# A change to a kernel

A Trainium2 kernel in Tile. Each change is traced through the code before it is run; then its result is given, and at the end why.

## The inputs

From the reference program:

~~~python
D_MODEL = 1024
BATCH = 1
SEQ = 256
DEPTH = 1
N_META = 16
RET_HEADS = 8
RET_QK_DIM = 128
RET_V_DIM = 128
RET_CHUNK = 128
ROPE_BASE = 10000.0
LRU_WIDTH = D_MODEL
LRU_BLOCKS = 4
LRU_BLOCK = LRU_WIDTH // LRU_BLOCKS
CONV_WIDTH = 4
LRU_C = 8.0
FFN_HIDDEN = ((8 * D_MODEL // 3 + 255) // 256) * 256
RET_QK = RET_HEADS * RET_QK_DIM
RET_V = RET_HEADS * RET_V_DIM
IN_COLS = 2 * RET_QK + 2 * RET_V + 2 * LRU_WIDTH + 2 * D_MODEL
NORM_EPS = 1e-6
CHUNK = 64
D_MIX = D_MODEL
D_MLSTM = D_MIX // 2
N_MLSTM_HEADS = 4
DH_MLSTM = D_MLSTM // N_MLSTM_HEADS
CONV_W = 4
D_GMLP = D_MIX - D_MLSTM
N_GMLP_GROUPS = 8
DG_GMLP = D_GMLP // N_GMLP_GROUPS
GMLP_BLOCK = 128
D_IN = 4 * D_MLSTM + 2 * N_MLSTM_HEADS + 2 * D_GMLP
N_EXPERT_GROUPS = 4
EXPERTS_PER_GROUP = 8
N_EXPERTS = N_EXPERT_GROUPS * EXPERTS_PER_GROUP
TOP_K = 2
D_FF_EXPERT = 512
MOE_BLOCK = 128
EPS = 1e-6
_drawn_inputs = setup_inputs
def setup_inputs(seed=0):
    out = dict(first_inputs(seed))
    for name, value in second_inputs(seed + 1).items():
        if name != "x":
            out[name + "_2"] = value
    return out
def setup_inputs(seed=0):
    import zlib
    import numpy as np
    out = dict(_drawn_inputs(seed))
    spreads = {}
    factors = {'lru_ba': 64.0,
     'lru_bx': 44.841,
     'b_igate_2': 64.0,
     'g_mlstm_out_2': 12.014,
     'g_gmlp_v_2': 49.28,
     'b_spatial_2': 64.0,
     'g_gmlp_out_2': 11.611,
     'b_router_group_2': 48.812,
     'b_router_expert_2': 24.703,
     'final_g_2': 8.382,
     'ffn_norm_w': 2.741,
     'norm2_g_2': 7.123}
    for name, (base, spread) in spreads.items():
        noise = np.random.default_rng([zlib.crc32(name.encode()), seed]).standard_normal(out[name].shape)
        drawn = base * np.exp(spread * noise) if base else spread * noise
        out[name] = __import__('jax').numpy.asarray(drawn.astype(out[name].dtype))
    for name, factor in factors.items():
        out[name] = (out[name] * factor).astype(out[name].dtype)
    return out
~~~

## The kernel

This version passes the check below. Parts that the changes do not touch are left out, as marked.

~~~python
import math
from collections import deque
from contextlib import ExitStack
import numpy as np
import concourse.bass as bass
import concourse.tile as tile
from concourse import mybir
from concourse.bass import ds
F32 = mybir.dt.float32
F32R = mybir.dt.float32r
BF16 = mybir.dt.bfloat16
I32 = mybir.dt.int32
AF = mybir.ActivationFunctionType
OP = mybir.AluOpType
AX = mybir.AxisListType
PSUM = bass.MemoryType.PSUM
D = 1024
T = 256
NM = 16
TT = T + NM
H = 8
FFN = 2816
NF = FFN // 128
NE = 32
EPS = 1e-6
RING = 5
NHI = 4
NLO = 3
RING2 = 3
NSTAT = 1
NDYN = NE - NSTAT
NDENSE = 3
NLEAD = 4
NPRE = 6
NPOOL = 12
DPR = [0, 2, 1, 1, 1, 1, 0, 0, 0, 0, 0, 0, 2, 2, 2, 2, 3, 3]
HK = [(0, 2), (2, 1), (2, 3)]
BIG = 16384.0
_VT = {}
_o = 0
for _n, _w in (("mixw", 8), ("convw", 32), ("convb", 8), ("ba", 8), ("bx", 8), ("lam", 8), ("ffnw", 8),
               ("finw", 8), ("n1g", 8), ("convqk", 32), ("bsp", 8), ("bif", 1), ("n2gc", 8), ("gy", 8), ("gk", 24), ("gt", 16),
               ("eps", 1), ("one", 1), ("slot", 16), ("km", 1), ("ka", 1)):
    _VT[_n] = _o
    _o += _w
NVT = _o
_RW = {"gv": (0, 512), "fing": (512, 1024), "brt": (1536, 36), "n2g": (1572, 1024)}
IOW = 400
def slot_blocks():
    by = {1: [], 2: [], 4: []}
    p = NDENSE
    while p < NDYN:
        cap = 512 // (p + 1)
        e = 1 if cap > 64 else 2 if cap > 32 else 4
        by[e].append((list(range(p, min(p + e, NDYN))), 128 // e))
        p += e
    assert [len(by[e]) for e in (1, 2, 4)] == [4, 4, 4]
    s, d, q = by[1], by[2], by[4]
    return [[q[0]], [d[0], s[0]], [q[1]], [d[1], s[1]], [d[2], s[2]], [d[3], s[3]], [q[3], q[2]]]
def slot_groups():
    return [g for b in slot_blocks() for g in b]
def build(tc, h, out, dbg=None, stop=None):
    nc = tc.nc
    ctx = ExitStack()
    with ctx:
        _build(tc, nc, h, out, ctx, dbg, stop)
def _build(tc, nc, h, out, ctx, dbg, stop):
    ctx.enter_context(tc.manual_schedule())
    V, S, G, PE, SP = nc.vector, nc.scalar, nc.gpsimd, nc.tensor, nc.sync
    P0 = ctx.enter_context(tc.tile_pool(name="p0", bufs=1))
    ring = ctx.enter_context(tc.tile_pool(name="ring", bufs=RING))
    splitp = ctx.enter_context(tc.tile_pool(name="split", bufs=1))
    ps1 = ctx.enter_context(tc.tile_pool(name="ps1", bufs=1, space=PSUM))
    def ps_mm():
        return ps1.tile([128, 512], F32, name="mm", bufs=4)
    def ps_sa():
        return ps1.tile([128, 512], F32, name="sa", bufs=2)
    def ps_tp():
        return ps1.tile([128, 512], F32, name="tp", bufs=2)
    VT = P0.tile([128, NVT], F32, name="VT")
    CS = P0.tile([128, 256], F32, name="CS")
    XS = P0.tile([128, 8, TT], F32, name="XS")
    H1 = P0.tile([128, 8, TT], F32, name="H1")
    FR = [P0.tile([128, 8, TT], F32R, name=f"FR{i}") for i in range(4)]
    ones = P0.tile([128, 128], F32, name="ones")
    ssA = P0.tile([128, T], F32, name="ssA")
    ssB = P0.tile([128, T], F32, name="ssB")
    ident = CS[:, 0:128]
    tri = CS[:, 128:256]
    def vt(name, i=0, n=1):
        c = _VT[name] + i
        return VT[:, c:c + n]
    nch = h["wd"].shape[0]
    raws = {}
    st = {"ld": 0}
    def load_to(n):
        while st["ld"] < min(n, nch):
            i = st["ld"]
            t = ring.tile([128, 2048], F32, name="raw")
            SP.dma_start(t, h["wd"][i])
            raws[i] = t
            st["ld"] += 1
    his, los = {}, {}
    def half(u):
        return raws[u // 2][:, (u % 2) * 1024:(u % 2) * 1024 + 1024]
    def split_hi(u):
        if u in his or u >= 2 * nch:
            return
        load_to(u // 2 + RING)
        his[u] = splitp.tile([128, 1024], F32R, name="whi", bufs=NHI)
        S.activation(his[u], half(u), AF.Copy)
    def split_lo(u):
        if u in los or u >= 2 * nch:
            return
        los[u] = splitp.tile([128, 1024], F32R, name="wlo", bufs=NLO)
        V.tensor_tensor(los[u], half(u), his[u].bitcast(F32), op=OP.subtract)
    side = []
    done = set()
    tags = set()
    def chain(*fns, tag=None, after=()):
        assert tag not in tags
        tags.add(tag)
        side.append((deque(fns), tag, after))
    def step(c):
        c[0].popleft()()
        if not c[0]:
            side.remove(c)
            if c[1]:
                done.add(c[1])
    def advance(n):
        for c in [c for c in side if done.issuperset(c[2])][:n]:
            step(c)
    def need(tag):
        while tag not in done:
            step(next(c for c in side if done.issuperset(c[2])))
    late = []
    cur = {"u": 0}
    def run_late(upto):
        while late and late[0][0] <= upto:
            late.pop(0)[2]()
    def flush(tag=None):
        while late and (tag is None or any(x[1] == tag for x in late)):
            late.pop(0)[2]()
    def unit(mm, stages=(), n=1, before=None, tag=None):
        u = cur["u"]
        cur["u"] += 1
        for i in range(u, u + NHI):
            split_hi(i)
            if i < u + NLO:
                split_lo(i)
        if before:
            before()
        mm(his.pop(u), los.pop(u))
        run_late(u)
        for i, f in enumerate(stages):
            late.append((u + 1 + i, tag, f))
        late.sort(key=lambda x: x[0])
        advance(n)
    def mm3(o, whi, wlo, xhi, xlo, start, stop, flip=False):
        ops = [(whi, xhi), (whi, xlo), (wlo, xhi)]
        for i, (a, b) in enumerate(ops):
            if flip:
                a, b = b, a
            PE.matmul(o, a, b, start=start and i == 0, stop=stop and i == 2)
    UH, UL, CH, CL = FR
    S.dma_start(VT, h["vt"])
    raws[0] = ring.tile([128, 2048], F32, name="raw")
    st["ld"] = 1
    SP.dma_start(raws[0][:, 0:1024], h["wd"][0, :, 0:1024])
    S.dma_start(XS[:, 0:2], h["xt"][:, 0:2])
    V.memset(ones, 1.0)
    S.activation(ssB[:, 0:128], ones, AF.Copy)
    for k in range(2, 8, 2):
        SP.dma_start(XS[:, k:k + 2], h["xt"][:, k:k + 2])
    SP.dma_start(raws[0][:, 1024:2048], h["wd"][0, :, 1024:2048])
    pax = ExitStack()
    ctx.enter_context(pax)
    PA = pax.enter_context(tc.tile_pool(name="pa", bufs=1, side="right"))
    COS = PA.tile([128, TT], F32, name="COS")
    SIN = PA.tile([128, TT], F32, name="SIN")
    RST = PA.tile([128, TT], F32, name="RST")
    SP.dma_start(COS, h["rope"][0])
    SP.dma_start(SIN, h["rope"][1])
    SP.dma_start(CS, h["cs"])
    LIN = PA.tile([128, 8, TT + 3], F32, name="LIN")
    C = PA.tile([128, 8, TT], F32, name="C")
    K = PA.tile([128, 8, TT], F32, name="K")
    Q = PA.tile([128, 8, T], F32, name="Q")
    VV = PA.tile([128, 2, D], F32, name="VV")
    VM = PA.tile([NM, D], F32, name="VM")
    I = PA.tile([128, 8, TT], F32, name="I")
    GR = PA.tile([128, 8, T], F32, name="GR")
    O = PA.tile([128, 8, TT], F32, name="O")
    R = XS
    sq = O
    ssum = PA.tile([128, TT], F32, name="rot", bufs=2)
    V.memset(LIN[:, :, 0:3], 0.0)
    split_hi(0)
    split_lo(0)
    for k in range(8):
        S.activation(UH[:, k], XS[:, k], AF.Copy, scale=vt("mixw", k))
        V.scalar_tensor_tensor(UL[:, k], XS[:, k], vt("mixw", k), UH[:, k].bitcast(F32), OP.mult, OP.subtract)
    split_hi(1)
    split_lo(1)
    S.activation(sq, XS, AF.Square)
    V.tensor_reduce(ssum, sq.rearrange("p k t -> p t k"), AX.X, OP.add)
    def first_norm():
        p = ps_sa()
        PE.matmul(p[:, :TT], ones, ssum, start=True, stop=True)
        S.activation(RST, p[:, :TT], AF.Sqrt, scale=1.0 / D, bias=vt("eps"))
# ... lines 211 to 220 stand in the diff
        unit(mm, [lambda f=f: f(o["p"]) for f in stages], adv, tag=tag, before=before)
    def proj4(xh, xl, stages, before):
        ps = {}
        for i in range(4):
            def mm(hi, lo, i=i):
                for j in range(2):
                    m = 2 * (i % 2) + j
                    if i < 2:
                        ps[m] = ps_mm()
                    for kk in range(4):
                        k = 4 * (i // 2) + kk
                        b = (4 * j + kk) * 128
                        mm3(ps[m][:, :T], hi[:, b:b + 128], lo[:, b:b + 128], xh[:, k, 0:T], xl[:, k, 0:T],
                            k == 0, k == 7)
            st_ = []
            if i >= 2:
                ms = (2 * (i % 2), 2 * (i % 2) + 1)
                for s in range(max(len(stages[m]) for m in ms)):
                    st_.append(lambda s=s, ms=ms: [stages[m][s](ps[m]) for m in ms if s < len(stages[m])])
            unit(mm, st_, before=before[i // 2] if i % 2 == 0 else None)
    def proj8(xh, xl, stages, before=None, n=1, mid=None):
        ps = {}
        for i in range(8):
            def mm(hi, lo, i=i):
                if i < 4:
                    ps[i] = ps_mm()
                p = ps[i % 4]
                for kk in range(4):
                    if mid and (i, kk) == mid[:2]:
                        mid[2]()
                    k = 4 * (i // 4) + kk
                    for j in range(2):
                        b = (4 * j + kk) * 128
                        for x, (w, z) in enumerate(((hi, xh), (hi, xl), (lo, xh))):
                            PE.matmul(p[:, j * T:j * T + T], w[:, b:b + 128], z[:, k, 0:T],
                                      start=k == 0 and j == 0 and x == 0, stop=k == 7 and x == 2,
                                      skip_group_check=True)
            st_ = [lambda f=f, p=i - 4: f(ps[p]) for f in stages[i - 4]] if i >= 4 else ()
            unit(mm, st_, n, before=(before or {}).get(i), tag=("p8", i - 4) if i >= 4 else None)
    def two(p):
        return p.rearrange("p (j t) -> p j t", j=2)
    def scaled(dst, m, c0, n, off=0):
        def f(p):
            V.tensor_tensor(dst[:, m, off:off + n], p[:, :n], RST[:, c0:c0 + n], op=OP.mult)
        return f
    def rot(dst, m, c0, n):
        o = {}
        def f(p):
            V.tensor_tensor(dst[:, m, 0:n], p[:, :n], COS[:, c0:c0 + n], op=OP.mult)
            t = o["t"] = PA.tile([128, TT], F32, name="rot", bufs=2)
            S.activation(t[0:64, :n], p[64:128, :n], AF.Copy)
            S.activation(t[64:128, :n], p[0:64, :n], AF.Copy)
        def g(p):
            t = o["t"]
            G.tensor_tensor(t[:, :n], t[:, :n], SIN[:, c0:c0 + n], op=OP.mult)
            G.tensor_tensor(dst[:, m, 0:n], dst[:, m, 0:n], t[:, :n], op=OP.add)
        return f, g
    def conv(m):
        def f0():
            S.activation(C[:, m], LIN[:, m, 0:TT], AF.Identity, scale=vt("convw", m), bias=vt("convb", m))
        def f1():
            for j in range(1, 4):
                V.scalar_tensor_tensor(C[:, m], LIN[:, m, j:j + TT], vt("convw", 8 * j + m), C[:, m],
                                       OP.mult, OP.add)
        def f2():
            S.activation(CH[:, m], C[:, m], AF.Copy)
        def f3():
# ... lines 288 to 296 stand in the diff
    def sp_a():
        lam = vt("lam", 0, 8)
        V.scalar_tensor_tensor(spt[0], lam, -1.0, lam, OP.mult, OP.max)
        S.activation(spt[0], spt[0], AF.Exp, scale=-1.0)
    def sp_b():
        a = spt
        V.tensor_scalar(a[1], a[0], 2.0, None, OP.add)
        V.reciprocal(a[1], a[1])
        V.tensor_tensor(a[0], a[0], a[1], op=OP.mult)
        V.tensor_tensor(a[1], a[0], a[0], op=OP.mult)
        V.memset(a[2], 2.0 / 17.0)
        for n in (15, 13, 11, 9, 7, 5, 3, 1):
            V.tensor_tensor(a[2], a[2], a[1], op=OP.mult)
            V.tensor_scalar(a[2], a[2], 2.0 / n, None, OP.add)
        V.tensor_tensor(a[2], a[2], a[0], op=OP.mult)
        V.tensor_scalar(a[3], vt("lam", 0, 8), -1.0, 0.0, OP.mult, OP.max)
        V.tensor_tensor(a[2], a[2], a[3], op=OP.add)
        V.tensor_scalar(sp8, a[2], 8.0, None, OP.mult)
    chain(sp_a, sp_b, tag="sp")
    for m in range(8):
        chain(*conv(m), tag=f"conv{m}")
    def v_evac(m):
        o = {}
        def f(p):
            t = o["t"] = PA.tile([128, TT], F32, name="vt", bufs=2)
            V.tensor_tensor(t, p[:, :TT], RST, op=OP.mult)
        def g(p):
            t = o["t"]
            q = o["q"] = ps_tp()
            PE.transpose(q[:, 0:128], t[:, NM:NM + 128], ident)
            PE.transpose(q[:, 128:256], t[:, NM + 128:], ident)
            PE.transpose(q[0:NM, 256:384], t[:, 0:NM], ident)
        def e(p):
            q = o["q"]
            S.activation(VV[:, :, m * 128:m * 128 + 128], q[:, 0:256].rearrange("p (j e) -> p j e", j=2), AF.Copy)
            S.activation(VM[:, m * 128:m * 128 + 128], q[0:NM, 256:384], AF.Copy)
        return f, g, e
    for m in range(8):
        proj(UH, UL, 0, TT, *v_evac(m), adv=2, tag="qkv")
    for m in range(8):
        proj(UH, UL, 0, TT, *rot(K, m, 0, TT), adv=2, tag="qkv")
    for m in range(8):
        proj(UH, UL, NM, T, *rot(Q, m, NM, T), adv=2, tag="qkv")
    need("conv7")
    flush("qkv")
    def gates(g):
        o = {}
        def mm(hi, lo):
            o["p"] = []
            for i in range(4):
                p = ps_mm() if g % 2 == 0 else ps_sa() if i < 2 else ps_tp()
                o["p"].append(p)
                for k in range(2):
                    b = (i * 2 + k) * 128
                    mm3(p[:, :TT], hi[:, b:b + 128], lo[:, b:b + 128], CH[:, 2 * g + k], CL[:, 2 * g + k],
                        k == 0, k == 1)
        def evac():
            for i in range(4):
                m = 2 * g + i % 2
                S.activation((R if i < 2 else I)[:, m], o["p"][i][:, :TT], AF.Sigmoid,
                             bias=vt("ba" if i < 2 else "bx", m))
        unit(mm, [evac], tag="gates")
    X = H1
    Y = O
    GL = LIN[:, :, 0:T]
    fl = lambda t: t.rearrange("p k t -> p (k t)")
    need("sp")
    for g in range(4):
        gates(g)
    flush("gates")
    def lru1():
        V.tensor_tensor(R, R, sp8.unsqueeze(2).to_broadcast([128, 8, TT]), op=OP.mult)
        G.tensor_tensor(C, C, I, op=OP.mult)
    def lru2():
        S.activation(X, R, AF.Exp, scale=-1.0)
    def lru3():
        S.activation(R, R, AF.Tanh)
    def lru4():
        S.activation(Y, X, AF.Square)
    def lru5():
# ... lines 377 to 381 left out
        V.tensor_tensor(R, R, C, op=OP.mult)
# ... lines 383 to 389 left out
    def ret(hd):
        o = {}
        e = slice(hd * 128, hd * 128 + 128)
        def f0():
            p = o["p"] = ps_sa()
            p2 = o["p2"] = ps_tp()
# ... lines 396 to 414 left out
        def f3():
            p = o["p"]
            junk = PA.tile([128, TT], F32, name="rot", bufs=2)
# ... lines 418 to 424 left out
        V.tensor_tensor(ssq, ssq, gt, op=OP.mult)
        V.tensor_tensor(ssq, ssq, gt, op=OP.mult)
# ... lines 427 to 429 left out
        V.tensor_tensor(rsc, rsc, gt, op=OP.mult)
        o3 = fl(O)[:, 0:2 * D].rearrange("p (a e) -> p a e", e=128)
        V.tensor_tensor(o3, o3, rsc.unsqueeze(2).to_broadcast([128, 16, 128]), op=OP.mult)
    def ret_t(i):
        o = {}
        h2 = slice(2 * i, 2 * i + 2)
        def f0():
            p = o["p"] = ps_tp() if i % 2 else ps_sa()
# ... lines 438 to 445 left out
        def f3():
            V.tensor_tensor(CL[:, h2, 0:T], GR[:, h2], CH[:, h2, 0:T].bitcast(F32), op=OP.subtract)
        return f0, f1, f2, f3
    for m in range(8):
        proj(UH, UL, NM, T, scaled(GL, m, NM, T), adv=1, tag="gl")
# ... lines 451 to 454 left out
    def gelu_b():
        G.tensor_tensor(GL, GL, R[:, :, NM:], op=OP.mult)
# ... lines 457 to 460 left out
    for m in range(8):
        proj(UH, UL, NM, T, scaled(GR, m, NM, T), adv=2, tag="gr")
# ... lines 463 to 469 left out
    for m in range(8):
        proj(UH, UL, NM, T, scaled(GA, m, NM, T), adv=2, tag="ga")
    for m in range(8):
        proj(UH, UL, NM, T, scaled(GB, m, NM, T), adv=3, tag="ga")
# ... lines 474 to 485 left out
    def split_a():
        S.activation(UH[:, :, 0:T], GL, AF.Copy)
    def split_b():
        V.tensor_tensor(UL[:, :, 0:T], GL, UH[:, :, 0:T].bitcast(F32), op=OP.subtract)
# ... lines 490 to 494 left out
    for m in range(8):
        def ev(p, m=m):
            V.tensor_tensor(MIX[:, m], p[:, :T], GA[:, m], op=OP.mult)
        proj(CH, CL, 0, T, ev, tag="mix")
    need("sig")
    flush("mix")
    for m in range(8):
        def ev(p, m=m):
            t = PA.tile([128, TT], F32, name="rot", bufs=2)
# ... lines 504 to 507 left out
        def ev3(p, m=m):
            V.tensor_tensor(CL[:, m, 0:T], MIX[:, m], CH[:, m, 0:T].bitcast(F32), op=OP.subtract)
        proj(UH, UL, 0, T, ev, ev2, ev3, tag=("mix", m))
# ... lines 511 to 519 left out
    def h1_stages(m):
# ... lines 521 to 523 left out
        def ev2(p):
            S.activation(UH[:, m, 0:T], H1[:, m, 0:T], AF.Copy, scale=vt("ffnw", m))
            sf()
        def ev3(p):
            V.scalar_tensor_tensor(UL[:, m, 0:T], H1[:, m, 0:T], vt("ffnw", m), UH[:, m, 0:T].bitcast(F32),
                                   OP.mult, OP.subtract)
# ... lines 530 to 533 left out
    for m in range(4, 8):
        proj(CH, CL, 0, T, *h1_stages(m), tag=("h1", m))
# ... lines 536 to 575 left out
    def ffn_stages(m):
# ... lines 577 to 589 left out
        def u4(p):
            V.tensor_tensor(W2["FL"][:, m], o["u"], W2["FH"][:, m].bitcast(F32), op=OP.subtract)
# ... lines 592 to 597 left out
    proj4(UH, UL, [s0[0], s0[1], s1[0], s1[1]], [None, before_second])
    for m in range(2, NF):
        g_, u_ = ffn_stages(m)
        proj(UH, UL, 0, T, *g_, tag="ff")
        proj(UH, UL, 0, T, *u_, tag="ff")
# ... lines 603 to 606 left out
    def h2_stages(m, p):
# ... lines 608 to 616 left out
        def e3():
            V.scalar_tensor_tensor(WL[:, m, 0:T], HF[:, m, 0:T], vt("n1g", m), WH[:, m, 0:T].bitcast(F32),
                                   OP.mult, OP.subtract)
# ... lines 620 to 625 left out
    for u in range(NF):
        fin = [m for m in range(8) if u * 8 <= m * NF + NF - 1 < u * 8 + 8]
        o = {}
        def mm(hi, lo, u=u):
            for b in range(8):
                m, k = divmod(u * 8 + b, NF)
                if k == 0:
                    cp[m] = ps_mm()
# ... lines 634 to 640 left out
        unit(mm, [lambda i=i, f=stage: f(i) for i in range(3)] if fin else (),
             before=(lambda: flush("ff")) if u == 2 else None, tag=("h2", max(fin)) if fin else None)
# ... lines 643 to 653 left out
    V.tensor_tensor(WIL, W2["WIF"], WIH.bitcast(F32), op=OP.subtract)
    V.tensor_tensor(WSP, WSP, tri.unsqueeze(1).to_broadcast([128, 8, 128]), op=OP.mult)
    G.tensor_tensor(WR, WR, vt("n2gc", 0, 8).unsqueeze(2).to_broadcast([128, 8, 36]), op=OP.mult)
# ... lines 657 to 659 left out
    def open_mix():
# ... lines 661 to 663 left out
        B["E"] = [fl(P0.tile([128, 8, TT], F32, name=f"FR{i}")) for i in range(2)]
# ... lines 665 to 679 left out
        V.tensor_tensor(b, b, a, op=OP.mult)
        S.activation(b, b, AF.Sqrt, scale=1.0 / D, bias=vt("eps"))
        V.reciprocal(b, b)
        V.tensor_tensor(rAB, a, b, op=OP.mult)
# ... lines 684 to 690 left out
    def x1_task(k):
        def f():
            x = HF[:, 2 * k:2 * k + 2, 0:T]
            G.tensor_tensor(x, x, B["RAB"][:, 1].unsqueeze(1).to_broadcast([128, 2, T]), op=OP.mult)
# ... lines 695 to 740 left out
    def if3():
        V.scalar_tensor_tensor(fb, IFB[32:36], 0.0, fa, OP.min, OP.subtract)
        V.tensor_tensor_scan(fc, oz[32:36], fb, 0.0, OP.mult, OP.add)
        V.tensor_copy(GM[:, 0], fc)
        V.tensor_tensor(GM[:, 1], IFB[0:4], GM[:, 0], op=OP.subtract)
# ... lines 746 to 748 left out
    def if4():
        p = fo["q"] = ps_tp()
# ... lines 751 to 782 left out
    def m_s():
        o = {}
        def f0(a):
            for hd in (2 * a, 2 * a + 1):
                p = o[hd] = ps_tp() if a else ps_sa()
# ... lines 788 to 798 left out
    GS = slot_groups()
# ... lines 800 to 873 left out
    def pre_split(nhi, nlo):
# ... lines 875 to 881 left out
        while dn["lo"] < min(nlo, dn["hi"]):
            j, u = halves[dn["lo"]]
            lo = spl[j, u] = splitp.tile([128, 1024], F32R, name="wlo", bufs=NLO)
            (G if dn["lo"] % 2 and dn["lo"] < NPOOL else V).tensor_tensor(lo, raw_cols(place[j], u * 1024, u * 1024 + 1024), sph[j, u].bitcast(F32),
                            op=OP.subtract)
# ... lines 887 to 889 left out
    def rows_proj(xh, xl, *stages, adv=2, tag=None):
        o = {}
        for i in range(4):
            def mm(hi, lo, i=i):
                if i == 0:
                    o["p"] = [ps_mm(), ps_mm()]
                for kk in range(2):
                    k = 2 * i + kk
                    for t in range(2):
                        c = slice(t * 128, t * 128 + 128)
                        mm3(o["p"][t], hi[:, kk * 512:kk * 512 + 512], lo[:, kk * 512:kk * 512 + 512],
                            xh[:, k, c], xl[:, k, c], k == 0, k == 7, flip=True)
            unit(mm, [lambda f=f: f(o["p"]) for f in stages] if i == 3 else (), adv, tag=tag)
# ... lines 903 to 928 left out
    def m_num(t, a):
        o = {}
        def f0():
            p = ps_tp() if a else ps_sa()
# ... lines 933 to 990 left out
    def new_y():
        B["Y"] = [P0.tile([128, 8, TT], F32R, name=f"FR{i}") for i in range(2)]
    def y_t(a):
        o = {}
        def f0():
            for i in range(2):
                p = o[i] = ps_tp()
# ... lines 998 to 1002 left out
        def f1(i):
            YH, YL = B["Y"]
            for j in range(2):
# ... lines 1006 to 1008 left out
                V.scalar_tensor_tensor(YL[:, k, 0:T], p, vt("gy", k), YH[:, k, 0:T].bitcast(F32), OP.mult, OP.subtract)
        return f0, lambda: f1(0), lambda: f1(1)
    ex(1)
    rows_proj(WH, WL, ev_v, adv=4, tag="v")
    ex(2)
    flush("v")
    rows_proj(WH, WL, ev_o, adv=4, tag="o")
# ... lines 1016 to 1021 left out
    rows_proj(WH, WL, ev_vg, adv=2, tag="vg")
# ... lines 1023 to 1029 left out
    rows_proj(WH, WL, ev_ug, adv=4, tag="ug")
# ... lines 1031 to 1049 left out
    def ht_stages(i):
# ... lines 1051 to 1058 left out
        def e3(p):
            for m in (2 * i, 2 * i + 1):
                V.scalar_tensor_tensor(XTL[:, m, 0:T], HT[:, m, 0:T], vt("n2gc", m), XTH[:, m, 0:T].bitcast(F32),
                                       OP.mult, OP.subtract)
# ... lines 1063 to 1065 left out
    def mid_wo():
        run_late(cur["u"] - 1)
# ... lines 1068 to 1072 left out
    def before_wo(i):
        def f():
            ex(RING2 + 2 + i // 2)
            if i == 4:
                need("yg")
                need("x1")
                lg["p"] = ps_tp()
# ... lines 1080 to 1091 left out
    ps_gu, ps_dn, ps_tr, ps_ga = ps_sa, ps_mm, ps_tp, ps_tp
# ... lines 1093 to 1116 left out
        V.tensor_tensor(sqt2[0], sqt2[0], sqt2[2], op=OP.add)
        hs[3][0](lg["h"])
        S.activation(sqt2[3], HT3, AF.Square)
    def l_split():
        for m in range(4, 8):
            S.activation(XTH[:, m, 0:T], HT[:, m, 0:T], AF.Copy, scale=vt("n2gc", m))
        G.tensor_tensor(xt3, HT3, vt("n2gc", 6, 2).unsqueeze(2).to_broadcast([128, 2, T]), op=OP.mult)
        G.tensor_tensor(XTL[:, 6:8, 0:T], xt3, XTH[:, 6:8, 0:T].bitcast(F32), op=OP.subtract)
    def l_split2():
        for m in (4, 5):
            V.scalar_tensor_tensor(XTL[:, m, 0:T], HT[:, m, 0:T], vt("n2gc", m), XTH[:, m, 0:T].bitcast(F32),
                                   OP.mult, OP.subtract)
# ... lines 1129 to 1135 left out
        V.tensor_tensor(dn2, row(ident, 128), bc(rn, 128), op=OP.mult)
# ... lines 1137 to 1162 left out
    def xn_lo(t):
        def f():
            V.tensor_tensor(XNL[:, t], XN[:, t], XNH[:, t].bitcast(F32), op=OP.subtract)
# ... lines 1166 to 1189 left out
    G.tensor_tensor(triB, tri, ident, op=OP.subtract)
    G.memset(onB, 1.0)
# ... lines 1192 to 1210 left out
        V.tensor_tensor(EB, E1, E2, op=OP.add)
    def r_exp():
        V.tensor_tensor(ge[:, :, 0:4], LGg, bc(pg, 4), op=OP.subtract)
        V.tensor_tensor(ge[:, :, 4], p2, p1, op=OP.subtract)
# ... lines 1215 to 1218 left out
        V.tensor_tensor(w1, w1, gs, op=OP.mult)
# ... lines 1220 to 1247 left out
        V.tensor_tensor(kr, kr, key_a, op=OP.add)
# ... lines 1249 to 1252 left out
        V.scalar_tensor_tensor(kr, eq, 1.0, base_r, OP.mult, OP.mult, accum_out=kc[:, 2:3])
# ... lines 1254 to 1271 left out
        V.tensor_tensor(WD, WD, bc(w1, 32), op=OP.mult)
        V.tensor_tensor(tb, row(iota[:, 0:32], 32), bc(q2, 32), op=OP.is_equal)
        V.tensor_tensor(tb, tb, bc(w2, 32), op=OP.mult)
        V.tensor_tensor(WD, WD, tb, op=OP.add)
# ... lines 1276 to 1292 left out
    def r_db():
        for i, x in enumerate((d1, d2)):
            V.tensor_tensor(DB[:, i], bc(x, 8), row(goff[:, 0:16:2], 8), op=OP.subtract)
# ... lines 1296 to 1307 left out
    def dense_half(job, u):
# ... lines 1309 to 1332 left out
        if c < 4:
# ... lines 1334 to 1339 left out
            def e1():
                g = sg[0]
                E = G if place[job] < NPOOL // 2 else V
                E.tensor_tensor(g[:, 0], g[:, 0], g[:, 1], op=OP.mult)
                S.activation(HIH[:, c], g[:, 0], AF.Copy)
                E.tensor_tensor(HIL[:, c], g[:, 0], HIH[:, c].bitcast(F32), op=OP.subtract)
# ... lines 1346 to 1403 left out
    def group_job(g, c):
        ps, R_ = GS[g]
        E = len(ps)
        rows = E * R_
        need(f"gather{g // 2}" if c < 4 else f"prep{g}")
        raw = [raw_of("d", p, c) for p in ps]
# ... lines 1410 to 1441 left out
        def e0():
# ... lines 1443 to 1448 left out
            V.scalar_tensor_tensor(yl[0:rows], p[0:rows], ws[0:rows, 0:1], yh[0:rows].bitcast(F32),
                                   OP.mult, OP.subtract)
# ... lines 1451 to 1458 left out
    def more():
        for i in (2, 3):
            free.append([fl(P0.tile([128, 8, TT], F32, name=f"FR{i}"))[:, 0:2048]])
# ... lines 1462 to 1493 left out
    for w, (what, job, u) in enumerate(work):
# ... lines 1495 to 1518 left out
        t = cur["t"] = cur.get("t", 0) + 1
        run_late(t + 0.5)
        for i, f in enumerate(ev):
            late.append((t + 1 + i + 0.5 * (i > 0), ("h" if c < 4 else "y", kind, x), f))
        late.sort(key=lambda l: l[0])
# ... lines 1524 to 1559 left out
def pack(inp):
# ... lines 1561 to 1567 left out
    o["xt"] = np.ascontiguousarray(xall.T.reshape(8, 128, TT).transpose(1, 0, 2))
# ... lines 1569 to 1597 left out
    mid = TT / 2
# ... lines 1599 to 1626 left out
    ang = (np.arange(TT, dtype=f)[:, None] * inv[None, :]).astype(f).T
# ... lines 1628 to 1639 left out
    for g, (ps, rows) in enumerate(gs):
        for j, q in enumerate(ps):
# ... lines 1642 to 1659 left out
~~~

## The check

Each version is built for the chip and then run in the instruction-level simulator with its race detector on. The run must end, and the outputs must be finite and agree with the reference within bounds. A version can fail by a data race, a semaphore race, a deadlock, NaN or inf, wrong values, a read of memory that it has not written, or a refusal by the build. The simulator fills memory that was never written with NaN and refuses most reads of bytes that still belong to an earlier tile. Tile gives a tile its slot at its first write; tiles of one tag take their slots in the order in which the code first writes them, while other ready work may be reordered; a deadlock over slots is found when the kernel is built.

## Change 1, to the kernel above

~~~diff
--- before.py
+++ after.py
@@ -211,10 +211,10 @@
         V.reciprocal(RST, RST)
         V.tensor_tensor(COS, COS, RST, op=OP.mult)
         V.tensor_tensor(SIN, SIN, RST, op=OP.mult)
-    def proj(xh, xl, c0, n, *stages, adv=1, tag=None, before=None):
+    def proj(xh, xl, c0, n, *stages, adv=1, tag=None, before=None, ps=ps_mm):
         o = {}
         def mm(hi, lo):
-            p = o["p"] = ps_mm()
+            p = o["p"] = ps()
             for k in range(8):
                 mm3(p[:, :n], hi[:, k * 128:k * 128 + 128], lo[:, k * 128:k * 128 + 128],
                     xh[:, k, c0:c0 + n], xl[:, k, c0:c0 + n], k == 0, k == 7)
@@ -288,9 +288,9 @@
             G.tensor_tensor(CL[:, m], C[:, m], CH[:, m].bitcast(F32), op=OP.subtract)
         return f0, f1, f2, f3
     for m in range(8):
-        proj(UH, UL, 0, TT, scaled(LIN, m, 0, TT, 3), adv=0, tag="lin")
+        proj(UH, UL, 0, TT, scaled(LIN, m, 0, TT, 3), adv=0, tag="lin", ps=ps_tp if 4 <= m < 6 else ps_mm)
         if m == 0:
-            late.insert(0, (cur["u"], None, first_norm))
+            late.insert(0, (cur["u"] + 1, None, first_norm))
     flush("lin")
     sp8 = PA.tile([128, 8], F32, name="sp8")
     spt = [PA.tile([128, 8], F32, name=f"sp_{i}") for i in range(4)]
~~~

### Trace

1. Hunks in order.
 - `proj` gains a parameter `ps=ps_mm`.
 - Its `mm` takes the tile from `ps()` in place of `ps_mm()`. This touches PSUM tags "mm" (4 slots) and "tp" (2 slots).
 - The "lin" loop passes `ps_tp` for m = 4 and 5 and `ps_mm` otherwise.
 - `first_norm` is entered in `late` with key `cur["u"] + 1` instead of `cur["u"]`. It writes RST and rescales COS and SIN.

2. The parameter. Inside `mm`, `ps` is the closure name from `proj`, a function that returns a [128, 512] F32 tile. Other printed calls of `proj` do not pass `ps`, so they keep `ps_mm`. `ps_mm` and `ps_tp` are defined before the `def`, so the default resolves. The loop's conditional is evaluated at the call, so m is not captured late. Nothing breaks here.

3. Shape in the tp tile. `p[:, :n]` with n = TT = 272 takes 1088 bytes, within one 2 KiB bank. The first matmul of `mm3` has start set at k = 0 and the last has stop set at k = 7, so each group opens its own bank, as the Trainium skill's PSUM page asks of a group's first matmul.

4. Do the two tp slots run out? Units 4 and 5 take one each. The evacuation of unit 4 is keyed 5 and is emitted in `run_late(5)`; that of unit 5 is keyed 6 and is emitted in unit 6. The next tp users are the `g` stages of `v_evac`, emitted after `flush("lin")`. Both slots have their readers emitted before a third tile is written. `first_norm` uses `ps_sa`, another tag. PSUM totals 4 + 2 + 2 = 8 banks, unchanged.

5. Key of `first_norm`, trip m = 0. `unit` sets u = 0 and cur["u"] = 1, then emits `mm` for m = 0. `run_late(0)` finds an empty list. It appends (1, "lin", scaled 0). Back in the loop, `late.insert(0, (2, None, first_norm))` gives the list [(2, first_norm), (1, scaled 0)], out of key order.

6. Trip m = 1. u = 1, and `mm` for m = 1 is emitted. `run_late(1)` tests `late[0][0] <= upto`, that is 2 <= 1, which is false, so nothing runs. Then (2, "lin", scaled 1) is appended and `late.sort(key=lambda x: x[0])` runs. Python's sort is stable, so the list becomes [(1, scaled 0), (2, first_norm), (2, scaled 1)].

7. Trip m = 2. u = 2, and `run_late(2)` pops scaled 0 first. This emits `V.tensor_tensor(dst[:, m, off:off + n], p[:, :n], RST[:, c0:c0 + n], op=OP.mult)` with m = 0, c0 = 0, n = 272. Only after that does it pop `first_norm`, whose `S.activation(RST, p[:, :TT], AF.Sqrt, ...)` is the write of RST, and then scaled 1.

8. Does anything write RST earlier? Before the loop, the printed code creates `RST = PA.tile([128, TT], F32, name="RST")`. The DMAs fill VT, XS, COS, SIN, CS and the `raws` tiles; the memsets touch ones and `LIN[:, :, 0:3]`; `ssum` is written by the reduce. None writes RST. The remaining RST lines are in `first_norm` itself. Chains cannot supply it either: adv=0, and the list `side` is still empty here. So the multiply for m = 0 reads RST with no write before it in program order.

9. Could dependency tracking reorder the read after the write? A read traced first makes the later write wait on it (write after read), so the tracking keeps the wrong order. The tile also gets its slot only at its first write, so at this read it has none or holds unwritten bytes. If it were let through, NaN would land in LIN's block 0 and flow through the convolution; the read itself comes earlier.

10. Middle and last trips. For m = 3, scaled 2 (key 3) follows the RST write, as do all later ones up to scaled 7 in `flush("lin")`. The four mm slots hold units 0, 1 and 2 when scaled 0 is emitted at unit 2, so no slot deadlock arises from the one-unit delay. COS and SIN are first used by the K projections, far later.

11. Weighing. The tag move to tp is clean. The certain fault is the inverted order of scaled 0 and `first_norm`, fixed in the emitted program on every schedule. It is met at the first VectorE evacuation of LIN. The forecast is a read of RST before anything has written it; a NaN further on would only be its consequence.

Verdict before the run: it reads memory that it has not written, or goes out of bounds (chance of passing: 3 in 100).

### Result

The version read memory that it had not written, or went out of bounds.

~~~text
RuntimeError: Attempt to read data for sbuf tensor RST_95 (id: 20) accessed memory that's uninitialized
~~~

## Trying a fix

Steps 5 to 8 found it: `RST_95` in the message is the tile RST, read by the first `scaled` multiply at key 1, while `first_norm`, its only writer, has key 2. A repair must place that multiply behind `first_norm`; this one also keeps the later key.

~~~diff
--- before.py
+++ after.py
@@ -291,4 +291,5 @@
         proj(UH, UL, 0, TT, scaled(LIN, m, 0, TT, 3), adv=0, tag="lin", ps=ps_tp if 4 <= m < 6 else ps_mm)
         if m == 0:
+            late[0] = (cur["u"] + 1,) + late[0][1:]
             late.insert(0, (cur["u"] + 1, None, first_norm))
     flush("lin")
~~~

With both entries at key 2 and a stable sort, unit 2 emits `first_norm`, then the multiplies for m = 0 and m = 1, so every read of RST follows its write. Three "mm" tiles are then live of four, and units 4 and 5 take the two "tp" slots, with their evacuations emitted before the next "tp" tile. The sum of PSUM banks stays at 8. A small risk remains in the left-out code, whose schedule the change barely touches. Chance of passing: 93 in 100.

The patched version passed the check.

The run confirms that issuing `first_norm` ahead of both multiplies removes the fault, though the patched version was not run on a chip. The patch cures it and keeps the later key and the "tp" tiles. The multiply for m = 0 is emitted in unit 2, as it already was in change 1; against the kernel before the change it comes a unit later, and its "mm" tile stays in use a unit longer. An empty stage ahead of `scaled` for m = 0 would also have given it key 2. The "tp" move was not run alone.

## Why change 1 failed

The deciding rule comes from the code: `run_late` tests only the head of `late`, and each unit's sort puts the list in key order, with ties in list order. Before the change, `late.insert(0, (cur["u"], None, first_norm))` gave a tie with the multiply for m = 0, and the front place won it.

A chip would be harmed too (not run): the multiply would scale block 0 of `LIN` by whatever RST's bytes held.

The trace in hindsight. The forecast was right, by the real cause. Step 7 decided it, on the list order worked out in steps 5 and 6. One aside in step 8 is false: "The remaining RST lines are in `first_norm` itself". `scaled` and `v_evac` also name RST, as readers; only the writes are confined to `first_norm`, so the conclusion holds. Step 9 left open whether the tile would lack a slot or hold unwritten bytes; the result reports a read of uninitialized memory. Its NaN remark was a conditional that was not run. The move of m = 4 and 5 to the tp tag, cleared in steps 3 and 4, stands in the patched version, which passed.

To carry over. When a callback that first writes a shared tile gets a new key in a deferred queue, replay the queue through its insert, head test and stable sort, and confirm that the callback still runs before every queued reader of that tile.
